# A change to a kernel

A Trainium2 kernel in raw Bass. Each change is traced through the code before it is run; then its result is given, and at the end why.

## The inputs

From the reference program:

~~~python
D_MODEL = 1024
BATCH = 1
SEQ = 256
DEPTH = 2
D_FF = 2816
FFN_RESID = 0.5
EPS = 1e-6
GM_WIDTH = 512
GM_GROUPS = 4
GM_GROUP_DIM = GM_WIDTH // GM_GROUPS
GM_CHUNK = 128
MLA_HEADS = 8
MLA_Q_RANK = 384
MLA_KV_RANK = 256
MLA_NOPE = 64
MLA_ROPE = 32
MLA_QK_DIM = MLA_NOPE + MLA_ROPE
MLA_V = 64
MLA_WIDTH = MLA_HEADS * MLA_V
ROPE_THETA = 10000.0
Q_BLOCK = 128
SSD_HEADS = 8
SSD_HEAD_DIM = 64
SSD_INNER = SSD_HEADS * SSD_HEAD_DIM
SSD_GROUPS = 2
SSD_STATE = 128
SSD_CONV = 4
SSD_CHUNK = 128
SSD_CONV_DIM = SSD_INNER + 2 * SSD_GROUPS * SSD_STATE
N_BRANCH = 3
BRANCH_WIDTH = 512
IN_WIDTHS = (2 * GM_WIDTH, MLA_Q_RANK, MLA_KV_RANK, MLA_ROPE, SSD_INNER, SSD_CONV_DIM, SSD_HEADS, N_BRANCH * D_MODEL)
IN_COLS = sum(IN_WIDTHS)
IN_OFFSETS = tuple(int(v) for v in np.cumsum(IN_WIDTHS)[:-1])
GRID_W = 64
CTX_LEN = 256
N_MIXERS = 4
MIX_RET, MIX_NAT, MIX_POOL, MIX_SWA = 0, 1, 2, 3
N_RET = len(range(MIX_RET, DEPTH, N_MIXERS))
NEG_INF = -1e30
ROPE_BASE = 10000.0
def setup_inputs(seed=0):
    out = dict(first_inputs(seed))
    for name, value in second_inputs(seed + 1).items():
        if name != "x":
            out[name + "_2"] = value
    return out
def setup_inputs(seed=0):
    import zlib
    import numpy as np
    out = dict(_drawn_inputs(seed))
    spreads = {}
    factors = {'gm_v_norm': 7.884,
     'mla_q_norm': 8.0,
     'mla_kv_norm': 6.185,
     'mla_q_gain': 8.0,
     'mla_k_gain': 8.0,
     'ssd_conv_b': 3.112,
     'b_mod_2': 6.347,
     'norm_g_2': 8.0,
     'ret_gn_g_2': 8.0,
     'nat_rpb_2': 64.0,
     'final_norm_g_2': 8.63}
    for name, (base, spread) in spreads.items():
        noise = np.random.default_rng([zlib.crc32(name.encode()), seed]).standard_normal(out[name].shape)
        drawn = base * np.exp(spread * noise) if base else spread * noise
        out[name] = jnp.asarray(drawn.astype(out[name].dtype))
    for name, factor in factors.items():
        out[name] = (out[name] * factor).astype(out[name].dtype)
    return out
~~~

## The kernel

This version passes the check below. Parts that the changes do not touch are left out, as marked.

~~~python
from contextlib import ExitStack
import concourse.bass as bass
from concourse import mybir
F32 = mybir.dt.float32
F32R = mybir.dt.float32r
I32 = mybir.dt.int32
ALU = mybir.AluOpType
ACT = mybir.ActivationFunctionType
AX = mybir.AxisListType.X
P = 128
D = 1024
KD = D // P
# ... lines 13 to 27 left out
RINGS = {"all": ALL, "short": SHORT, "long": LONG, "turned": TURNED, "values": VALUES, "pairs": PAIRS, "downs": DOWNS,
         "turns": TURNS, "mods": MODS, "params": PARAMS}
NRAW = 3
NSPLIT = 4
SLAB = 2048
PART = SLAB // 2
GATES_OF = {("g1", 0): 0, ("g1", 1): 1}
BEHIND_DOWN = {("mx", 0), ("mx", 1), ("f1", 1), ("f2", 0), ("f2", 1), ("g2", 0), ("g1", 0), ("r",), ("g1", 1), ("n",), ("last",)}
# ... lines 36 to 42 stand in the diff
def last_tile(name):
    return 3 if NEXT_T[name] == 512 else 1
def scaled_by(name, t):
    if name in (("f1", 0), ("last",)) or t != last_tile(name):
        return (("dve", 0, 512), ("act", 512, 512))
    return (("dve", 0, 256), ("dve", 256, 256), ("dve", 512, 256), ("act", 768, 256))
def scaled_part(name, t, k):
    return [c <= k * P < c + n for _, c, n in scaled_by(name, t)].index(True)
def tile_order(name, T):
    return (2, 3, 0, 1) if name == ("g1", 0) else tuple(range(T // P))
PARTS = 9
MOD_PARTS = {("f1", 0): (0, 1), ("f2", 0): (2, 3), ("f1", 1): (4, 5), ("f2", 1): (6, 7),
             ("g1", 0): (8, 9, 10), ("g2", 0): (11, 12, 13), ("g1", 1): (14, 15, 16, 17)}
# ... lines 56 to 62 left out
C_IDENT, C_U, C_CAUSAL, C_ONES, C_NAT, C_FREQ, C_FLIP, C_END = (
# ... lines 64 to 68 left out
KINDS = {
    "pe": {"projected": "xbc dtp zp uvp cqp ckvp gp bp qp kvp wop rqp rkp rvp rgp rwp nqp nkp nvp nwp",
           "turned": "turn ty xst bt wst qkt cols modtp", "scores": "sc rap", "probs_turned": "ptp nptp", "neighbour_scores": "nsp",
           "attended": "op nop rop", "scan_sums": "csb csp cbp spp", "scan_out": "yd stp yo"},
    "act": {"projection_kept": "xr z uv cq ckv xs btok q kv rqc rkc rv rg Y0 nq nk nv gate_rows",
            "columns_hi": "xv xh yh qkT pT rah", "gate_row": "grow", "parameters": "sincos lge alog scc_half scc", "mod_rows": "modrow",
            "lows_kept": "glow ulow", "probs": "pr npr", "probs_kept": "npT", "attended_hi": "yna", "scan": "cv dte expE expc st wexp", "squares": "ssa xn qkq"},
    "dve": {"parameters": "cols_copied angles lgx lg ctx_ready modc", "columns_hi": "xhv", "columns_lo": "xT yT ral rvl", "attended_lo": "yn",
# ... lines 77 to 79 left out
            "residual": "X X3 sgg nt Y Yg", "mean_square": "ms", "gate_cols": "gcol", "norm_cols": "aff wT", "sums_kept": "gsum usum"},
    "pool": {"rstd": "rstd", "three_heads": "Yg X3", "padding": "xr0", "keys_rope": "kpe", "bias": "nbias"},
# ... lines 82 to 84 left out
class Ledger:
    def __init__(self, nc, ctx, known):
        self.nc, self.ctx, self.known = nc, ctx, known
        self.events, self.count, self.sems = {}, {}, {}
        self.bank_of, self.freed, self.params = {}, {}, 16
# ... lines 90 to 101 left out
    def all_params(self):
        return self.known.params if self.known else 16
# ... lines 104 to 108 left out
    def inc(self, stage, *key, also=(), frees=None):
        name = f"{self.name}_{KIND.get((self.name, stage), stage)}"
        n = self.l.count[name] = self.l.count.get(name, 0) + 1
        for event in ((stage, *key), *also):
            self.l.events[event] = (name, n)
        if frees is not None:
            self.l.freed[frees] = (name, n)
        return self.l.sem(name), 1
    def at(self, *event):
        return self.l.value(event)
# ... lines 119 to 121 left out
    def add(self, key, src, kt, n, by_columns=False):
# ... lines 123 to 132 left out
class Modulation:
    def __init__(self, slabs, w):
        self.halves, self.loads, self.steps, self.sums, self.rows, self.turns, self.columns = [], {}, {}, {}, {}, {}, {}
        for name, parts in MOD_PARTS.items():
            first, base = slabs.index[name, "gate", 0], len(self.halves)
            point = [mod_point(name, len(parts), i) for i in range(KD * len(parts))]
            for i, at in enumerate(point):
                c, k = parts[i // KD], i % KD
                q = base + i // 2
                if k % 2 == 0:
                    l, part = divmod(c, PARTS)
                    src = w["w_mod_2"][l][P * k:P * k + 2 * P, D * part:D * part + D]
# ... lines 145 to 154 left out
    def rows(m, k0, kt, c0, n):
        return m[k0 * P:(k0 + kt) * P, c0:c0 + n].rearrange("(k p) n -> p k n", p=P)
# ... lines 157 to 207 left out
        for i, part in enumerate("qk"):
            s.add(("r" + part, h), rows(m, 0, KD, 1024 * i + 256 * h, 256), KD, 256, by_columns=True)
        for i, part in enumerate("vg"):
# ... lines 211 to 217 left out
    for i, part in enumerate("qk"):
# ... lines 219 to 227 left out
def build(nc, w, consts, out, known):
    slabs = plan(w)
    mods = Modulation(slabs, w)
    with ExitStack() as ctx:
# ... lines 232 to 246 left out
        X = place("X", [P, 4, D])
        cols = place("cols", [P, 4, P])
# ... lines 249 to 272 left out
        rowt = arena("rowt", [P, 4, P], 24 * KB)
# ... lines 274 to 331 left out
        Y = arena("Y", [P, 4, D], 54 * KB)
        rt = arena("rt", [P, 2, 512], 70 * KB)
        gbm = arena("gbm", [P, 2, D], 30 * KB)
# ... lines 335 to 347 left out
        ident = cst[:, C_IDENT:C_IDENT + P]
        upper = cst[:, C_U:C_U + P]
        ones = cst[:, C_ONES:C_ONES + P]
        banks = ctx.enter_context(nc.psum_tensor("bank", [P, BANKS, 512], F32))
        bank = [banks[:, i, :] for i in range(BANKS)]
# ... lines 353 to 355 left out
        def unit(*key):
            return bank[L.known.bank_of[key]] if L.known else bank[0]
# ... lines 358 to 363 left out
        def col(table, row, n=1):
# ... lines 365 to 385 left out
        ROWS = (114, 104, 88, 72)
# ... lines 387 to 389 left out
        def stripe(t, n, l):
            return t[:, l, n * 512:(n + 1) * 512]
        def mirrored(a):
            return a.rearrange("p (a c) -> p a c", c=64)[:, :, ::-1]
        def view(tile, key):
            _, _, kt, n, _ = slabs.items[slabs.index[key]]
            return tile[:, 0:kt * n].rearrange("p (k n) -> p k n", n=n)
        def part_views(key, part):
            i = slabs.part_index[key, part]
            _, _, k0, kt, c0, n = slabs.parts[i]
            src = view(raw[slabs.index[key] % NRAW], key)[:, k0:k0 + kt, c0:c0 + n]
            hi, lo = (t[i % NSPLIT][:, 0:kt * n].rearrange("p (k n) -> p k n", n=n) for t in (whi, wlo))
            return src, hi, lo
# ... lines 403 to 412 left out
        def _(sp):
            e = Signals(L, "sp")
            def slab_range(a, b):
                for s in range(a, b):
                    key, src, _, _, _ = slabs.items[s]
                    if s >= NRAW:
                        old, _, _, _, parts = slabs.items[s - NRAW]
                        sp.wait_ge(*e.at("hi", old, parts - 1))
# ... lines 421 to 433 left out
            for t in range(2):
                sp.dma_start(X[:, t, :], w["x"][0, t * P:(t + 1) * P, :]).then_inc(L.sem(f"x{t}_landed"), 16)
# ... lines 436 to 438 left out
            dst, src = next(row_loads())
            sp.dma_start(dst, src).then_inc(L.sem("gains_landed"), 16)
# ... lines 441 to 443 left out
            sp.dma_start(X[:, 2:4, :], w["ctx_2"][0].rearrange("(t p) n -> p t n", p=P)).then_inc(L.sem("ctx_landed"), 16)
# ... lines 445 to 453 left out
        def _(pe):
            e = Signals(L, "pe")
            def new(*key, ring="all"):
                u = RINGS[ring][L.units[ring] % len(RINGS[ring])]
                L.units[ring] += 1
                L.bank_of[key] = u
                if u in L.held:
                    pe.wait_ge(*L.reader_of(L.held[u]))
                L.held[u] = key
                return bank[u]
# ... lines 464 to 486 left out
            def split_ready(key, part):
                pe.wait_ge(*e.at("hi", key, part))
                pe.wait_ge(*e.at("lo", key, part))
                return part_views(key, part)[1:]
            def feature_major_arriving(key, T, units, xh, xl, norm, ring):
                w = {0: split_ready(key, 0)}
                held = [new(*u, ring=ring) for u in units]
                for k in range(KD):
                    pe.wait_ge(*e.at("xT", norm, k))
                    for mc in range(2):
# ... lines 497 to 503 left out
                        if k == KD - 1:
                            also = [("used", key, mc)]
                            if len(units) == 2 or mc == 1:
                                m.then_inc(*e.inc(*units[mc % len(units)], also=also))
                            else:
                                m.then_inc(*e.inc(*also[0]))
# ... lines 510 to 515 left out
            def feature_pairs(key, u, norm=None):
                w, ps = {}, {}
                def begun(mc):
                    pe.wait_ge(*e.at("hi", key, mc))
                    w[mc] = part_views(key, mc)[1:]
                    ps[mc] = new(*u, mc, ring="pairs")
                if norm:
                    order = [(0, 0), (0, 1), (1, 0), (1, 1)] + [(mc, k) for k in range(2, KD) for mc in range(2)]
# ... lines 524 to 529 left out
                for mc in range(2):
# ... lines 531 to 539 left out
                    else:
                        m.then_inc(*e.inc(*u, also=[("used", key, mc)]))
            def feature_major(key, T, units, xh, xl, norm=None, ring="all"):
# ... lines 543 to 546 left out
                for mc in range(2):
# ... lines 548 to 554 left out
                    if T == 512 or mc == 1:
                        m.then_inc(*e.inc(*units[u], also=[("used", key, mc)]))
# ... lines 557 to 559 left out
            def rows_by(key, name, ps, xh, xl, k0, total, parts=None, hidden=None, norm=None, ring="all"):
                tiles = sorted(ps)
                for part in parts or range(slabs.items[slabs.index[key]][4]):
# ... lines 563 to 567 left out
                    for t in tiles:
# ... lines 569 to 575 left out
                        if last:
                            m.then_inc(*e.inc(*name, t, also=[("used", key, part)] if t == tiles[-1] else []))
# ... lines 578 to 581 left out
            def rows_by_tile(keys, name, ps, xh, xl, k0, total, ring="all", ahead_of_tile=lambda t: None):
                tiles = sorted(ps)
                for t in tiles:
# ... lines 585 to 588 left out
                    for key in keys:
                        for part in range(slabs.items[slabs.index[key]][4]):
# ... lines 591 to 599 left out
                            if k == total:
                                m.then_inc(*e.inc(*name, t, also=used))
# ... lines 602 to 611 left out
            def turn_in(name, T):
                order, ps = tile_order(name, T), []
                if name == ("g1", 0):
                    groups = order[:2], order[2:3], order[3:]
                else:
                    groups = (order[:-1], order[-1:]) if name in BEHIND_DOWN else (order,)
                for tiles in groups:
                    for half in range(2):
                        ks = range(4 * half, 4 * half + 4)
                        if len(ps) < KD:
                            ps += [new("turn", name, k, ring="turns" if T == 256 or name == ("g1", 0) else "all") for k in ks]
                        for t in tiles:
                            if half == 0 and t in (order[0], order[-1]):
                                o = order[-1] * P
                                for _ in range(KEEP_BUSY[name][0 if t == order[0] else 1]):
                                    pe.transpose(ps[0][:, o:o + P], ident, ident)
                            for k in ks:
                                pe.wait_ge(*e.at("xn", name, t, scaled_part(name, t, k)))
                                for _ in range(1 + (KEEP_BUSY[name][2] if t == order[-1] and k == KD - 1 else 0)):
                                    m = pe.transpose(ps[k][:, t * P:(t + 1) * P], xn[:, t, k * P:(k + 1) * P], ident)
                                if t == order[-1]:
                                    m.then_inc(*e.inc("turn", name, k))
            def turn_y(name, src, chunks, T, ready, ring="all"):
                per = 512 // T
                for u in range((chunks + per - 1) // per):
                    ps = new("ty", name, u, ring=ring)
                    for j in range(per):
# ... lines 639 to 641 left out
                        for t in tiles_of(T):
                            pe.wait_ge(*e.at(*ready, t))
                            m = pe.transpose(ps[:, j * T + t * P:j * T + (t + 1) * P],
                                             src[:, t, c * P:(c + 1) * P], ident)
                    m.then_inc(*e.inc("ty", name, u))
            def gate_row(l):
                pe.wait_ge(*e.at("gcol", l))
                ps = new("growp", l)
                m = pe.transpose(ps[0:48, 0:P], gcol, ident)
                m.then_inc(*e.inc("growp", l))
            def ffn(name, T):
                turn_in(name, T)
                L.units["pairs"] = 0
                if name == ("g1", 0):
                    L.units["all"] = 0
                for g in range(GROUPS):
                    for half, part in enumerate(("gate", "up")):
                        if g == 9 and half == 1 and name in GATES_OF:
                            gate_row(GATES_OF[name])
                        first = name if g + half == 0 else None
                        if T == 256:
                            feature_pairs((name, part, g), (part, name, g), first)
                        else:
                            feature_major((name, part, g), T, [(part, name, g, i) for i in range(2)], *xT[T], norm=first)
                        if name == ("f1", 0) and g + half == 0:
# ... lines 667 to 670 left out
                ring = "downs" if T == 256 else "all"
                for n in range(2):
                    ps = dict.fromkeys(tiles_of(T))
                    k0 = 0
                    for d in range(6 if n == 0 else 4):
                        k0 = rows_by((name, "down", n, d), ("down", name, n), ps, *hv, k0, KF,
# ... lines 677 to 695 stand in the diff
                nm = ("mx", l)
                def project(name, units, norm=None, ring="all"):
                    token_major([((name, l), 0), ((name, l), 1)], units, range(2), *xT[256], norm=norm, ring=ring)
                def gate_banks(br, n):
                    return {t: new("gp", l, br, n, t, ring="long" if br else "all") for t in range(2)}
                def gate_part(br, n, ps, part):
# ... lines 702 to 709 left out
                def scan_sums(c):
                    pe.wait_ge(*e.at("daU", l, c))
                    for h2 in range(2):
                        ps = new("csb", l, c, h2, ring="values" if c else "all")
                        m = pe.matmul(ps[:, :], ones, E_[:, 4 * h2:4 * h2 + 4, :], start=True, stop=True)
                        m.then_inc(*e.inc("csb", l, c, h2))
                    ps = new("csp", l, c, ring="turned" if c else "all")
# ... lines 717 to 719 left out
                    ps = new("cbp", l, c, ring="turned" if c else "all")
# ... lines 721 to 724 left out
                def scan_inside(c):
                    pe.wait_ge(*e.at("MT", l, c))
                    ps = new("yd", l, c, ring="short" if c else "all")
# ... lines 728 to 731 left out
                def head_turned(h):
# ... lines 733 to 735 left out
                    ps = new("qkt", l, h, ring="short")
                    for i in range(2):
                        for t in range(2):
                            m = pe.transpose(ps[0:QK, 256 * i + t * P:256 * i + (t + 1) * P],
                                             qk[:, t, 8 * i + h, :], ident)
                    m.then_inc(*e.inc("qkt", l, h))
                def attention(i):
                    if -1 <= i < HEADS - 1:
                        head_turned(i + 1)
                    if 0 <= i < HEADS:
                        h = i
                        pe.wait_ge(*e.at("qkT", l, h))
                        ps, a = new("sc", l, h, ring="short"), qkT[h % 3]
# ... lines 749 to 751 left out
                    if 1 <= i <= HEADS:
                        h = i - 1
                        pe.wait_ge(*e.at("pr", l, h))
                        ps = new("ptp", l, h, ring="short")
                        for j in range(3):
                            m = pe.transpose(ps[:, j * P:(j + 1) * P], pr[:, h % 2, j * P:(j + 1) * P], ident)
# ... lines 758 to 783 left out
                for k in range(2):
                    wh, wl = split_ready(("kv", l), k)
                    for n, t in ps:
                        m = mm3(ps[n, t][:, :], ckTh[:, k, t * P:(t + 1) * P], ckTl[:, k, t * P:(t + 1) * P],
                                wh[:, 0, n * 512:(n + 1) * 512], wl[:, 0, n * 512:(n + 1) * 512], k == 0, k == 1)
                        if k == 1:
                            also = [("used", ("kv", l), 1)] if n + t == 2 else []
                            m.then_inc(*e.inc("kvp", l, n, t, also=also))
# ... lines 792 to 974 left out
            def pair_attended(p):
# ... lines 976 to 980 left out
                ps = new("nop", p, ring="values")
# ... lines 982 to 990 left out
            for i in range(2, 20):
# ... lines 992 to 995 left out
                if i == 17:
                    pe.wait_ge(*e.at("yn", 3))
                    nw[0] = {t: new("nwp", 0, t, ring="short") for t in range(2)}
                    rows_by((("nw", 0), 0), ("nwp", 0), nw[0], *xT[256], 0, 8)
                if i == 18:
                    nw[1] = {t: new("nwp", 1, t, ring="short") for t in range(2)}
# ... lines 1002 to 1008 left out
            ffn(("g2", 1), 256)
        FIRST = {(f, l): ((f, l), "gate", 0) for f in ("f1", "f2", "g1", "g2") for l in range(DEPTH)}
# ... lines 1011 to 1013 left out
        def first_slab(until, name):
            if name in FIRST:
                until(slabs.part_index[FIRST[name], 1])
# ... lines 1017 to 1028 left out
                ahead(until, (name, "down", n, d))
        @block.scalar
        def _(act):
            e = Signals(L, "act")
            split = [0]
            def until(s):
                while split[0] <= min(s, len(slabs.parts) - 1):
# ... lines 1036 to 1042 stand in the diff
                    if i >= NSPLIT:
                        act.wait_ge(*e.at("used", *slabs.parts[i - NSPLIT][0:2]))
                    nc.scalar.activation(hi, src, ACT.Copy).then_inc(*e.inc("hi", key, part))
            A = nc.scalar.activation
            squared = []
            def squares(name, t, n):
                act.wait_ge(*e.at("X", name, t, n))
                if squared:
                    act.wait_ge(*e.at(*squared[-1]))
                squared.append(("ssa", name, t, n))
                A(junk_a[:, :], stripe(X, n, t), ACT.Square, scale=D ** -0.5,
                  accum_out=small[:, 4 * n + t:4 * n + t + 1]).then_inc(*e.inc("ssa", name, t, n))
            def first_squares(name, T):
                for t in range(T // P):
                    if squared_on_act(name, t):
                        squares(name, t, 0)
            def norm(name, T):
                def scaled(t):
                    act.wait_ge(*e.at("rstd", name, t))
                    if name == ("last",):
                        act.wait_ge(*e.at("by_gain", t))
                        A(fo[:, t, OUT[1]], fo[:, t, OUT[1]], ACT.Copy, scale=small[:, 8 + t:9 + t])\
                            .then_inc(*e.inc("out_row", t, 1))
                        return
                    for i, (engine, c, n) in enumerate(scaled_by(name, t)):
                        if engine == "act":
                            A(xn[:, t, c:c + n], X[:, t, c:c + n], ACT.Copy, scale=small[:, 8 + t:9 + t])\
# ... lines 1070 to 1081 stand in the diff
                if name == ("f1", 0):
                    squares(name, 1, 1)
                    for t in order:
                        scaled(t)
                    return
                for t in order:
                    if name == ("g1", 0) and t == 2:
                        act.wait_ge(*e.at("used", (("f2", 1), "down", 1, 3), 1))
                    if scales and name in BEHIND_DOWN:
                        scaled(scales.pop())
                    if t % 2 and (name, t) != (("g1", 0), 3):
                        squares(name, t, 1)
                    if scales:
                        scaled(scales.pop())
                    scales.append(t)
                first_slab(until, name)
                scaled(scales.pop())
            def turned(name, T, gain, bias):
                xTh = xT[T][0]
                act.wait_ge(*e.at("aff", name))
                if not bias:
                    for k in range(KD):
# ... lines 1104 to 1111 stand in the diff
                    for who in range(T // 256):
                        m = A(xn[:, 2 * who:2 * who + 2, k * P:(k + 1) * P],
                              unit("turn", name, k)[:, 256 * who:256 * who + 256].rearrange("p (t c) -> p t c", c=P),
                              ACT.Identity, scale=gain(k, who), bias=bias(k, who))
                    m.then_inc(*e.inc("xv", name, k, frees=("turn", name, k)))
            def turned_y(name, chunks, T, dst, gain=None):
                per = 512 // T
# ... lines 1119 to 1129 left out
            def mod_rows(name, at):
                if (name, at) in mods.rows:
# ... lines 1132 to 1134 left out
                    if name == ("g2", 0):
# ... lines 1136 to 1146 left out
            def short_hidden(name):
# ... lines 1148 to 1150 left out
                for g in range(GROUPS):
# ... lines 1152 to 1157 left out
                    if name == ("f1", 0):
# ... lines 1159 to 1166 left out
            def ffn(name, T, nxt):
                if T == 256:
                    short_hidden(name)
                for g in range(GROUPS if T == 512 else 0):
                    for i in range(2):
# ... lines 1172 to 1174 left out
                        if (g * (T // 256) + i) >= 2:
                            g2, i2 = divmod(g * (T // 256) + i - 2, T // 256)
                            act.wait_ge(*e.at("hidden", name, g2, i2))
# ... lines 1178 to 1202 left out
            def parameters(g):
                if g == 0:
                    act.wait_ge(*e.at("cols_copied", 2))
                    A(scc[:, :, 0], cols[:, 2, CC:CC + 8], ACT.Silu).then_inc(*e.inc("scc_half", 0))
                    A(scc[:, :, 1], cols[:, 2, CC + 8:CC + 16], ACT.Silu).then_inc(*e.inc("scc"))
# ... lines 1208 to 1376 left out
            for dst, src in list(row_loads())[1:GAIN_LOADS]:
                act.dma_start(dst, src).then_inc(L.sem("norms_landed"), 16)
# ... lines 1379 to 1405 left out
            def first_rows(n):
                for t in range(4):
                    act.wait_ge(*e.at("rwp", 0, n, t))
                    A(stripe(Y, n, t), unit("rwp", 0, n, t)[:, :], ACT.Copy).then_inc(*e.inc("Y0", n, t, frees=("rwp", 0, n, t)))
# ... lines 1410 to 1497 left out
            for n in range(2):
                for half in range(2):
                    ahead(until, (("nv", n), half))
                for t in range(4):
                    act.wait_ge(*e.at("nvp", n, t))
                    A(stripe(nv, n, t), unit("nvp", n, t)[:, :], ACT.Copy).then_inc(*e.inc("nv", n, t, frees=("nvp", n, t)))
# ... lines 1504 to 1510 left out
            first_squares(("g2", 1), 256)
            block_two_ffn("g2", 1, 2, 256, ("last",))
            norm(("last",), 256)
        @block.vector
        def _(dve):
# ... lines 1516 to 1522 left out
            def until(s):
                while split[0] <= min(s, len(slabs.parts) - 1):
                    key, part = slabs.parts[split[0]][0:2]
                    split[0] += 1
                    src, hi, lo = part_views(key, part)
                    dve.wait_ge(*e.at("hi", key, part))
                    nc.vector.tensor_tensor(lo, src, hi.bitcast(F32), ALU.subtract).then_inc(*e.inc("lo", key, part))
            V = nc.vector
            TT, TS, STT = V.tensor_tensor, V.tensor_scalar, V.scalar_tensor_tensor
            def sumsq(dst, a, junk):
                return V.tensor_tensor_reduce(junk, a, a, 1.0, 0.0, ALU.mult, ALU.add, dst)
            def rstd_asked(name, src, n, width):
                TS(src, src, 1.0 / width, EPS, ALU.mult, ALU.add).then_inc(*e.inc("ms", name))
            def rstd(name, src, n, width):
                rstd_asked(name, src, n, width)
                dve.wait_ge(*e.at("rstd", name))
            def squares(name, t, n):
                dve.wait_ge(*e.at("X", name, t, n))
                a = stripe(X, n, t)
                link(V.tensor_tensor_reduce(junk_v[:, :], a, a, 1.0 / D, 0.0, ALU.mult, ALU.add,
                                            small[:, 4 * n + t:4 * n + t + 1]))
            def first_squares(name, T):
                for t in range(T // P):
                    if not squared_on_act(name, t):
                        squares(name, t, 0)
            def mean_square(name, t):
                if squared_on_act(name, t):
                    dve.wait_ge(*e.at("ssa", name, t, 1))
                STT(small[:, t:t + 1], small[:, t:t + 1], EPS, small[:, 4 + t:5 + t], ALU.add, ALU.add)\
                    .then_inc(*e.inc("ms", name, t))
            def context_squares():
                nm = ("g1", 0)
                dve.wait_ge(L.sem("ctx_landed"), 16)
                V.memset(small[:, 2:4], 0.0).then_inc(*e.inc("ctx_ready", also=[
                    ("X", nm, t, n) for t in (2, 3) for n in range(2)]))
                dve.wait_ge(*e.at("ctx_ready"))
                for n in range(2):
                    squares(nm, 2, n)
                for t in (2, 3):
                    mean_square(nm, t)
            def norm(name, T, rows=None, tiles=4):
                def scaled(t):
                    if t % 2 and (name, t) != (("g1", 0), 3) and name not in (("g2", 0), ("f1", 0)):
                        mean_square(name, t)
                    dve.wait_ge(*e.at("rstd", name, t))
                    for i, (engine, c, n) in enumerate(scaled_by(name, t)):
                        if engine == "dve":
                            TS(xn[:, t, c:c + n], X[:, t, c:c + n], small[:, 8 + t:9 + t], None, ALU.mult)\
# ... lines 1571 to 1584 stand in the diff
                    first_slab(until, name)
                    return
                if name == ("f1", 0):
                    squares(name, 0, 1)
                    for t in order:
                        mean_square(name, t)
                    dve.wait_ge(*e.at("first_cols"))
                    V.tensor_copy(cols[:, 0, 0:16], unit("first_cols")[:, 0:16])\
                        .then_inc(*e.inc("cols_copied", "first", also=[("aff", name)], frees=("first_cols",)))
# ... lines 1594 to 1602 stand in the diff
                    if name == ("g1", 0) and t == 2:
                        dve.wait_ge(*e.at("used", (("f2", 1), "down", 1, 3), 1))
                    if scales and name in BEHIND_DOWN:
                        scaled(scales.pop())
                    if rows and t < tiles:
                        rows(t)
                    if t % 2 == 0 and t < tiles:
                        squares(name, t, 1)
                        mean_square(name, t)
                    if scales:
                        scaled(scales.pop())
                    scales.append(t)
                scaled(scales.pop())
                if T == 512:
                    first_slab(until, name)
            def turned(name, T, gain, bias):
                xTh, xTl = xT[T]
                if bias:
# ... lines 1621 to 1625 left out
                    for k in range(KD):
                        dve.wait_ge(*e.at("xv", name, k))
                        V.tensor_copy(tc(xTh, k), xn[:, 0:T // P, k * P:(k + 1) * P]).then_inc(*e.inc("xhv", name, k))
# ... lines 1629 to 1631 left out
                    first_slab(until, name)
                    return
                for k in range(KD):
# ... lines 1635 to 1637 left out
                    if k == (1 if name[0] == "mx" else KD - 1):
                        first_slab(until, name)
# ... lines 1640 to 1657 left out
            def mod_half(name, at, who):
                for c, k, q in mods.steps.get((name, at), ()):
# ... lines 1660 to 1668 left out
                    if who:
                        m.then_inc(*e.inc("mod_step", c, k, also=[("mod_read", q)] if k % 2 else []))
                if who:
                    mod_columns(name, at)
            def mod_steps(name, at):
                for c, k, q in mods.steps.get((name, at), ()):
# ... lines 1675 to 1684 left out
                    m.then_inc(*e.inc("mod_step", c, k, also=[("mod_read", q)] if k % 2 else []))
# ... lines 1686 to 1743 left out
            def ffn(name, T, l=0, j=0, whos=(), nxt=None):
# ... lines 1745 to 1769 left out
                def rows(t, n=1):
                    dve.wait_ge(*e.at("down", name, n, t))
                    ps = unit("down", name, n, t)
                    if not whos:
                        STT(stripe(X, n, t), ps[:, :], 0.5, stripe(X, n, t), ALU.mult, ALU.add)\
                            .then_inc(*e.inc("X", nxt, t, n, frees=("down", name, n, t)))
                    else:
                        dve.wait_ge(*e.at("gb", name))
                        TT(sg[:, t % 2, :], ps[:, :], stripe(gb, n, t // 2), ALU.mult)\
                            .then_inc(*e.inc("sgg", name, n, t, frees=("down", name, n, t)))
                        dve.wait_ge(*e.at("sgg", name, n, t))
                        TT(stripe(X, n, t), sg[:, t % 2, :], stripe(X, n, t), ALU.add)\
                            .then_inc(*e.inc("X", nxt, t, n))
                for n in range(2):
                    for d in range(6):
                        down_ahead(until, name, n, d)
                        mod_steps(name, 22 + 6 * n + d)
                        if n == 1 and d == 1:
                            first_squares(nxt, NEXT_T[nxt])
                            if nxt == ("g1", 0):
                                context_squares()
                    if n == 0:
                        for t in tiles_of(T):
                            rows(t, 0)
                return rows
            def columns(i):
# ... lines 1796 to 1803 stand in the diff
                link(TS(a, cst[:, C_FREQ:C_FREQ + 16], bsum[:, 4 + t:5 + t], None, ALU.mult))
                link(TS(r, a, 1.0 / TWO_PI, None, ALU.mult))
                link(TS(r, r, 12582912.0, None, ALU.add))
                link(TS(r, r, -12582912.0, None, ALU.add))
                for c in (TP1, TP2, TP3):
                    link(STT(a, r, -c, a, ALU.mult, ALU.add))
                link(TS(cs16[:, t, 1, :], a, -1.0, None, ALU.mult))
# ... lines 1811 to 1813 left out
            def log1p(x, s, y, q):
                link(TS(s, x, 2.0, None, ALU.add))
                link(V.reciprocal(s, s))
# ... lines 1817 to 1823 left out
            def parameters(g):
# ... lines 1825 to 1827 left out
                elif g == 1:
                    dve.wait_ge(L.sem("small_landed"), L.all_smalls())
                    link(V.tensor_copy(bsum[:, 4:6], bsum[:, 0:2].bitcast(I32)))
# ... lines 1831 to 1848 left out
            gain1 = lambda row: (lambda k, who: col(0, row + k))
# ... lines 1850 to 1854 left out
            def mixers(l, rows):
# ... lines 1856 to 1875 left out
                def convolution(i):
                    dve.wait_ge(*e.at("xr", l, i))
                    for tap in range(4):
                        for ch in (2 * i, 2 * i + 1):
                            wc = col(1, CVW + 32 * l + 8 * tap + ch)
                            src = xr[:, ch, tap:tap + 256]
# ... lines 1882 to 1944 left out
                def merge(br, n):
                    for t in range(2):
# ... lines 1947 to 1952 left out
                        else:
# ... lines 1954 to 1956 left out
                            TT(stripe(merged, n, t), tmp[:, t, :], stripe(merged, n, t), ALU.add)\
                                .then_inc(*e.inc("merged", l, br, n, t, also=[("mg", l, n, t)] if br == 2 else []))
# ... lines 1959 to 1961 left out
                def scan_differences(c):
# ... lines 1963 to 1968 left out
                    V.tensor_copy(csc, unit("csp", l, c)[:, 0:16]).then_inc(*e.inc("csc", l, c, frees=("csp", l, c)))
# ... lines 1970 to 1974 left out
                    for h2 in range(2):
# ... lines 1976 to 1978 left out
                        m.then_inc(*e.inc("diff_half", l, c, h2, also=[("diff", l, c)], frees=("csb", l, c, h2)))
# ... lines 1980 to 2014 left out
                def attention(i, key, part):
# ... lines 2016 to 2027 left out
                    if 2 <= i < HEADS + 2:
# ... lines 2029 to 2034 left out
                        m.then_inc(*e.inc("yb_head", l, h, also=[("yb", l, 0), ("yb", l, 1)], frees=("op", l, h)))
# ... lines 2036 to 2132 left out
                def rows(t, n=1):
                    dve.wait_ge(*e.at("wop", l, n, t))
                    TT(stripe(X, n, t), unit("wop", l, n, t)[:, :], stripe(X, n, t), ALU.add)\
                        .then_inc(*e.inc("X", ("f2", l), t, n, frees=("wop", l, n, t)))
# ... lines 2137 to 2167 left out
            def rotated(part, dst, h):
# ... lines 2169 to 2181 left out
                m.then_inc(*e.inc("rope", h, part, also=[("rqk", h)], frees=("r" + part + "p", h, 0)))
                L.freed[("r" + part + "p", h, 1)] = L.events[("rope", h, part)]
                dve.wait_ge(*e.at("rope", h, part))
            def decays(h):
                if h:
                    dve.wait_ge(*e.at("ra", h - 1, 2))
                V.tensor_scalar(WX[:, :, 1, :], dist, 0.0, lgs[:, 2, h:h + 1], ALU.max, ALU.mult)
                link(V.tensor_scalar(wtmp[:, :, 1, :], dist, 0.0, lgs[:, 4, 4 + h:5 + h], ALU.min, ALU.mult))
# ... lines 2190 to 2203 left out
            def normalised(h):
                for t in range(5):
                    if t < 4:
                        o = 144 + 16 * (t % 2)
                        dve.wait_ge(*e.at("rop", h, t))
                        link(V.bn_stats(small[:, o:o + 6], unit("rop", h, t)[:, :]))
                        link(V.bn_aggr(small[:, o + 6:o + 8], small[:, o:o + 6]))
# ... lines 2211 to 2221 left out
                turned_y(("r", h), 4, 512, *rY(h), lambda c: col(1, GN + 4 * h + c))
            def row(h, t, n):
                dve.wait_ge(*e.at("rwp", h, n, t))
                dve.wait_ge(*(e.at("Y0", n, t) if h == 1 else e.at("Y", h - 1, n, t)))
                TT(stripe(Y, n, t), unit("rwp", h, n, t)[:, :], stripe(Y, n, t), ALU.add)\
                    .then_inc(*e.inc("Y", h, n, t, frees=("rwp", h, n, t)))
# ... lines 2228 to 2233 stand in the diff
                    .then_inc(*e.inc("Yg", 3, n, t, frees=("rwp", 3, n, t)))
                dve.wait_ge(*e.at("Yg", 3, n, t))
                gated(t, n, "X", ("g2", 0))
            for h in range(4):
                rotated("q", rq, h)
                if h == 1:
# ... lines 2240 to 2255 left out
                if h > 1:
                    for t in range(4):
                        row(h - 1, t, 0)
                if h:
# ... lines 2260 to 2263 left out
                    for t in range({1: 0, 2: 4, 3: 2}[h]):
                        row(h - 1, t, 1)
                    turned_out(h)
            for t in range(2, 4):
                row(2, t, 1)
# ... lines 2269 to 2273 left out
            rows = block_two_ffn("g2", 0, 2, 512, (0, 1), ("g1", 1), rows)
            rows = block_two_ffn("g1", 1, 0, 512, (0, 1), ("n",), rows)
# ... lines 2276 to 2283 left out
            def step(i):
                if i < 16:
# ... lines 2286 to 2288 left out
                    for s in range(2):
                        dve.wait_ge(*e.at("nsp", i, s))
                        m = V.tensor_reduce(small[:, o + s:o + s + 1], unit("nsp", i, s)[:, 256:512], AX, ALU.max)
# ... lines 2292 to 2298 left out
                if 1 <= i < 17:
                    o = 128 + 16 * ((i - 1) % 4)
                    dve.wait_ge(*e.at("npr", i - 1, 1))
                    V.reciprocal(small[:, o + 6:o + 8], small[:, o + 4:o + 6]).then_inc(*e.inc("nrs", i - 1))
# ... lines 2303 to 2326 left out
            def rows(t, n=1):
                dve.wait_ge(*e.at("nwp", n, t))
                dve.wait_ge(*e.at("gb", ("n",)))
                if n or t:
                    dve.wait_ge(*e.at("X", ("g2", 1), (t + 1) % 2, n if t else 0))
                TT(nt[:, :], unit("nwp", n, t)[:, :], stripe(gbn, n, 0), ALU.mult).then_inc(*e.inc("nt", n, t, frees=("nwp", n, t)))
                dve.wait_ge(*e.at("nt", n, t))
                TT(stripe(X, n, t), stripe(X, n, t), nt[:, :], ALU.add).then_inc(*e.inc("X", ("g2", 1), t, n))
# ... lines 2335 to 2354 left out
            dve.wait_ge(*e.at("X", nm, 1, 1))
# ... lines 2356 to 2359 left out
        def _(pool):
            e = Signals(L, "pool")
            minus_half = bsum[:, 8:9]
            def rstd(name, dst, src, n):
                pool.wait_ge(*e.at("ms", name))
                nc.gpsimd.tensor_tensor(dst, src, minus_half.to_broadcast([P, n]), ALU.pow).then_inc(*e.inc("rstd", name))
# ... lines 2366 to 2370 left out
            def small_loads():
                n = 0
                def first(dst, src):
                    pool.dma_start(dst, src).then_inc(L.sem("small_landed"), 16)
# ... lines 2375 to 2396 left out
            for dst, src in loads:
                pool.dma_start(dst, src).then_inc(L.sem("params_landed"), 16)
            L.params = 16 * len(loads)
            norm(("f1", 0), 256)
            small_loads()
            for l in range(DEPTH):
                if l:
                    norm(("f1", l), 256)
# ... lines 2405 to 2409 left out
                pool.wait_ge(*e.at("modtp", MOD_PARTS["f1", l][-1]))
# ... lines 2411 to 2430 left out
            norm(("g1", 0), 512)
            gate_rows_out(0)
            gate(("g1", 0), gb, 0, 0, 2, ("up", ("g1", 0), GROUPS - 1, 1))
            norm(("r",), 512)
            pool.dma_start(rcst[:, :], consts["rcst"]).then_inc(L.sem("rcst_landed"), 16)
            for h in range(4):
                if h == 3:
                    gate(("r",), gbm, 0, 1, 2, ("ra", 3, 2))
                for t in range(4):
                    o = 144 + 16 * (t % 2)
                    rstd(("ro", h, t), small[:, o + 8:o + 9], small[:, o + 7:o + 8], 1)
            def three_heads(t, n):
                y, x = stripe(Y, n, t), stripe(X, n, t)
                pool.wait_ge(*e.at("Y", 2, n, t))
                nc.gpsimd.tensor_tensor(y, y, stripe(gbm, n, t // 2), ALU.mult).then_inc(*e.inc("Yg", 2, n, t))
# ... lines 2446 to 2454 stand in the diff
            gate_rows_out(1)
            gate(("g1", 1), gb, 1, 0, 2, ("up", ("g1", 1), GROUPS - 1, 1))
            norm(("n",), 512)
            rpb = w["nat_rpb_2"]
            after = [("nqp", 3), ("nkp", 1, 1), ("nkp", 3, 1), ("nvp", 0, 3)]
            for q4 in range(4):
# ... lines 2461 to 2472 left out
            norm(("g2", 1), 256)
            gate(("g2", 1), gb, 1, 2, 1, ("up", ("g2", 1), GROUPS - 1))
            pool.wait_ge(*e.at("gsum", ("g2", 1), GROUPS - 1))
# ... lines 2476 to 2484 left out
def constants():
# ... lines 2486 to 2494 left out
    first = np.clip(c - 8, 0, 48)
    k = np.arange(64)
    inside = (k[None, :] >= first[:, None]) & (k[None, :] < first[:, None] + 16)
# ... lines 2498 to 2509 left out
def kernel(**inputs):
# ... lines 2511 to 2526 left out
    _, ledger = written(None)
    nc, _ = written(ledger)
    r = _run(nc, [arrays], core_ids=[0])
    return r.results[0]["out_dram"]
~~~

## The check

Each version is built for the chip and then run in the instruction-level simulator with its race detector on. The run must end, and the outputs must be finite and agree with the reference within bounds. A version can fail by a data race, a semaphore race, a deadlock, NaN or inf, wrong values, a read of memory that it has not written, or a refusal by the build. The simulator fills memory that was never written with NaN and refuses most reads of bytes that still belong to an earlier tile.

## Change 1, to the kernel above

~~~diff
--- before.py
+++ after.py
@@ -36,7 +36,7 @@
 NEXT_T = {("mx", 0): 256, ("f1", 1): 256, ("mx", 1): 256, ("f2", 0): 256, ("f2", 1): 256, ("g1", 0): 256, ("r",): 512,
           ("g2", 0): 512, ("g1", 1): 512, ("n",): 512, ("g2", 1): 256, ("last",): 256}
 KEEP_BUSY = {("mx", 0): (0, 8, 3), ("mx", 1): (0, 8, 3), ("f2", 0): (0, 10, 0), ("f2", 1): (0, 10, 0), ("f1", 1): (0, 8, 2),
-             ("g1", 0): (0, 0, 10), ("r",): (0, 6, 10), ("g2", 0): (0, 5, 10), ("g1", 1): (0, 6, 10), ("n",): (0, 6, 10),
+             ("g1", 0): (0, 0, 10), ("r",): (0, 6, 10), ("g2", 0): (0, 0, 10), ("g1", 1): (0, 6, 10), ("n",): (0, 6, 10),
              ("g2", 1): (14, 6, 0), ("f1", 0): (8, 2, 0)}
 def squared_on_act(name, t):
     return t % 2 == 1 or name == ("g2", 0)
@@ -677,19 +677,19 @@
                                      hidden=(lambda k: ("hidden", name, k // 2, T // 256 - 1)) if n == 0 else None, ring=ring)
                         mod_sums(name, 22 + 6 * n + d, T)
                 rows_by_tile([(name, "down", 1, d) for d in (4, 5)], ("down", name, 1), ps, *hv, k0, KF, ring=ring)
-            def turn_rows(i):
-                ps = new("cols", i, ring="params")
-                m = pe.transpose(ps[:, 0:ROWS[i]], rowt[0:ROWS[i], i, :], ident[0:ROWS[i], 0:ROWS[i]])
-                m.then_inc(*e.inc("cols", i))
             def turn_parameters():
                 pe.wait_ge(L.sem("cst_landed"), 16)
                 pe.wait_ge(L.sem("params_landed"), L.all_params())
                 pe.wait_ge(L.sem("norms_landed"), 16 * (GAIN_LOADS - 1))
+                ps = new("cols", ring="params")
                 for i in (1, 2, 3, 0):
-                    turn_rows(i)
+                    m = pe.transpose(ps[:, i * P:i * P + ROWS[i]], rowt[0:ROWS[i], i, :], ident[0:ROWS[i], 0:ROWS[i]])
+                    m.then_inc(*e.inc("cols", i))
             pe.wait_ge(L.sem("ident_landed"), 16)
+            first_columns = new("first_cols")
+            for _ in range(12):
+                pe.transpose(first_columns[:, P:2 * P], ident, ident)
             pe.wait_ge(L.sem("gains_landed"), 16)
-            first_columns = new("first_cols")
             m = pe.transpose(first_columns[:, 0:16], rowt[0:16, 0, :], ident[0:16, 0:16])
             m.then_inc(*e.inc("first_cols"))
             def mixers(l):
@@ -1036,7 +1036,7 @@
                     i = split[0]
                     key, part = slabs.parts[i][0:2]
                     split[0] += 1
-                    if i == 0:
+                    if i < 2:
                         continue
                     src, hi, _ = part_views(key, part)
                     act.wait_ge(*arrival(key))
@@ -1070,12 +1070,13 @@
                                 .then_inc(*e.inc("xn", name, t, i))
                 order, scales = tile_order(name, T), []
                 if name == ("g2", 0):
-                    for t in order:
-                        if t >= 2:
-                            scaled(t - 2)
-                        if t == 3:
-                            scaled(2)
-                        squares(name, t, 1)
+                    squares(name, 0, 1)
+                    squares(name, 1, 1)
+                    scaled(0)
+                    squares(name, 2, 1)
+                    scaled(1)
+                    squares(name, 3, 1)
+                    scaled(2)
                     first_slab(until, name)
                     scaled(3)
                     return
@@ -1104,8 +1105,6 @@
                         act.wait_ge(*e.at("turn", name, k))
                         A(xTh[:, k, :], unit("turn", name, k)[:, 0:256], ACT.Copy, scale=gain(k, 0))\
                             .then_inc(*e.inc("xh", name, k))
-                        if name == ("f1", 0) and k == 2:
-                            first_slab(until, name)
                     return
                 for k in range(KD):
                     act.wait_ge(*e.at("turn", name, k))
@@ -1571,14 +1570,15 @@
                                 .then_inc(*e.inc("xn", name, t, i))
                 order, scales = tile_order(name, T), []
                 if name == ("g2", 0):
-                    for t in order:
-                        if t >= 2:
-                            scaled(t - 2)
-                        if t == 3:
-                            mean_square(name, 2)
-                        rows(t)
-                        if t in (1, 2):
-                            mean_square(name, t - 1)
+                    rows(0)
+                    rows(1)
+                    mean_square(name, 0)
+                    rows(2)
+                    mean_square(name, 1)
+                    scaled(0)
+                    scaled(1)
+                    mean_square(name, 2)
+                    rows(3)
                     scaled(2)
                     mean_square(name, 3)
                     scaled(3)
@@ -1594,9 +1594,10 @@
                     for t in order:
                         scaled(t)
                     key = slabs.items[0][0]
-                    src, hi, _ = part_views(key, 0)
                     dve.wait_ge(*arrival(key))
-                    V.tensor_copy(hi, src).then_inc(*e.inc("hi", key, 0))
+                    for part in range(2):
+                        src, hi, _ = part_views(key, part)
+                        V.tensor_copy(hi, src).then_inc(*e.inc("hi", key, part))
                     dve.wait_ge(*e.at("cols_copied", "first"))
                     return
                 for t in order:
@@ -1796,8 +1797,8 @@
                 dve.wait_ge(*e.at("cols", i))
                 also = [("aff", (n, l)) for n in ("f1", "mx", "f2") for l in range(DEPTH)][1:] if i == 0 else []
                 first = 16 if i == 0 else 0
-                V.tensor_copy(cols[:, i, first:ROWS[i]], unit("cols", i)[:, first:ROWS[i]])\
-                    .then_inc(*e.inc("cols_copied", i, also=also, frees=("cols", i)))
+                V.tensor_copy(cols[:, i, first:ROWS[i]], unit("cols")[:, i * P + first:i * P + ROWS[i]])\
+                    .then_inc(*e.inc("cols_copied", i, also=also, frees=("cols",) if i == 0 else None))
             def angles(t):
                 a = cs16[:, t, 0, :]
                 r = small[:, 144:160]
@@ -2228,6 +2229,13 @@
             def gated(t, n, stage, key):
                 TT(stripe(X, n, t), stripe(X, n, t), stripe(Y, n, t), ALU.add).then_inc(*e.inc(stage, key, t, n))
             def rows(t, n=1):
+                if n == 1 and t < 2:
+                    row(3, t, n)
+                    dve.wait_ge(*e.at("Y", 3, n, t))
+                    TT(stripe(Y, n, t), stripe(Y, n, t), stripe(gbm, n, t // 2), ALU.mult).then_inc(*e.inc("Yg", 3, n, t))
+                    dve.wait_ge(*e.at("Yg", 3, n, t))
+                    gated(t, n, "X", ("g2", 0))
+                    return
                 dve.wait_ge(*e.at("rwp", 3, n, t))
                 dve.wait_ge(*e.at("X3", "r", t, n))
                 TT(stripe(Y, n, t), unit("rwp", 3, n, t)[:, :], stripe(gbm, n, t // 2), ALU.mult)\
@@ -2446,9 +2454,10 @@
                 pool.wait_ge(*e.at("Yg", 2, n, t))
                 nc.gpsimd.tensor_tensor(x, x, y, ALU.add).then_inc(*e.inc("X3", "r", t, n))
             pool.wait_ge(*e.at("gb", ("r",)))
-            for n in range(2):
-                for t in range(4):
-                    three_heads(t, n)
+            for t in range(4):
+                three_heads(t, 0)
+            for t in (3, 2):
+                three_heads(t, 1)
             norm(("g2", 0), 512)
             gate(("g2", 0), gb, 0, 2, 2, ("up", ("g2", 0), GROUPS - 1, 1))
             norm(("g1", 1), 512)
~~~

### Trace

1. The hunks, in order.
- `KEEP_BUSY[("g2",0)]` goes from (0,5,10) to (0,0,10): five filler transposes fewer in `turn_in`.
- PE `turn_parameters`: one `new("cols", ring="params")` replaces four; table i lands at columns `i*P : i*P+ROWS[i]`. Twelve filler transposes go into `first_columns[:, P:2*P]`, ahead of the `gains_landed` wait.
- ACT `until`: skips parts 0 and 1.
- ACT `norm(("g2",0))`: `squares` and `scaled` reordered.
- ACT `turned`: `first_slab` at `("f1",0)`, k == 2 removed.
- DVE `norm(("g2",0))`: `rows`, `mean_square`, `scaled` reordered.
- DVE `("f1",0)`: writes `hi` for parts 0 and 1 of slab 0.
- DVE `columns`: reads `unit("cols")` at `i*P + first`, frees the bank only at i == 0.
- DVE retention `rows`: a new path for n == 1, t < 2, on `Y`, `X`, `gbm`, events `Y`, `Yg`, `X`.
- Pool: `three_heads` drops (0,1) and (1,1), runs (3,1), (2,1).

2. Filler transposes. `first_columns[:, P:2*P]` is columns 128 to 255, 128 partitions, fp32, inside one bank. `ident` is covered by `pe.wait_ge(L.sem("ident_landed"), 16)`. DVE reads columns 0:16 of that bank only after `dve.wait_ge(*e.at("first_cols"))`, raised by the last transpose, and matmuls complete in program order. The fillers are done by then. The fillers removed from `turn_in` carried neither wait nor increment; the wait on `xn` sits in the loop below them and stays.

3. The shared `cols` bank, shapes. With `ROWS = (114, 104, 88, 72)` the writes are: i=1 columns 128:232, i=2 256:344, i=3 384:456, i=0 0:114. All end below 512 and are disjoint. DVE reads the same ranges, with 16:114 for i=0. Every column read is written. A transpose does not accumulate here, so clearing the written-bits of the bank harms no data.

4. The shared `cols` bank, ordering. PE issues four transposes back to back, each with `m.then_inc(*e.inc("cols", i))`, and no wait between them. `cols` is of kind "turned", so if the counter stands at c before, the events are i=1 at c+1, i=2 at c+2, i=3 at c+3, i=0 at c+4. DVE's `columns(i)` opens with `dve.wait_ge(*e.at("cols", i))`, unchanged.
- `columns(1)` waits for c+1 and reads columns 128:232 on all 128 partitions.
- The transposes for i=2, 3, 0 then still write columns 256:344, 384:456, 0:114 of the same bank, also on all 128 partitions, since the input `rowt[0:ROWS[i], i, :]` has 128 columns.

Does any wait hold those writes back, or hold the read until c+4? PE has none in the loop. DVE waits only on its own i. Before the change each i had its own unit from `new("cols", i, ring="params")`, and `new` waits for a bank's last reader before it reuses the bank, so c+1 covered every write to the unit being read. Now it covers one of four.

5. Is disjointness of columns enough? The Trainium skill, "PSUM — Partial Sum Buffer", states that a TensorE write and a VectorE read on one bank and quadrant collide even on disjoint columns, and that guarding must go by bank and quadrant, not by address. All four quadrants are shared here. The calls to `columns` are left out. The line `frees=("cols",) if i == 0 else None` releases the bank at i == 0, which is sound only with `columns(0)` as the last reader. In that order the first copy, for i in 1, 2 or 3, has waited for at most c+3 and is unordered with the write of i=0. Were `columns(0)` first, the bank would be freed ahead of three reads, which that release would not cover. A DVE wait on a "turned" value of c+4 or more before the first copy would close this, and the printed lines hold none. This is a PSUM bank conflict.

6. Parts 0 and 1 of the split. ACT skips both; DVE writes `hi` for both after `dve.wait_ge(*arrival(key))`, into `whi[0]` and `whi[1]` (NSPLIT = 4, first use, no `used` wait due). `e.inc("hi", key, part)` on DVE records the event under a DVE semaphore, and `split_ready`, DVE's `until` and SP's `sp.wait_ge(*e.at("hi", old, parts - 1))` look it up by key. For slab 0, with two parts as `FIRST` implies, SP waits on part 1's copy, which follows part 0's on DVE's FIFO queue. DVE's `lo` waits on `hi` for its own part. The removed ACT `first_slab` only produced part 1 and its `arrival` wait; the next `until` runs 0 and 1 as `continue` and starts at part 2 with its own `arrival`. Nothing is lost.

7. The `("g2",0)` norm, looking for a cycle. ACT: sq0, sq1, sc0, sq2, sc1, sq3, sc2, sc3, the same sequence the old loop gave. DVE: rows0, rows1, ms0, rows2, ms1, sc0, sc1, ms2, rows3, sc2, ms3, sc3.
- ms0 needs ACT sq0, which needs X(0,1) from rows0: met.
- ms1 needs sq1, from rows1: met.
- ACT sc0 needs rstd0, from ms0. DVE sc0 and sc1 need rstd0 and rstd1.
- ms2 needs sq2, behind ACT sc0 and rows2: met before rows3.
- sq3 needs rows3 and ACT sc1 (rstd1 from ms1); ms3 follows.

Pool's `norm(("g2",0))` comes after six `three_heads` calls, which need `("Y",2,n,t)` from DVE rows issued before this norm (`row(2, t, 1)` for t in 2, 3). rows2 needs X3(2,1) and rows3 needs X3(3,1); Pool makes both without waiting on the norm. Each `mean_square` runs once per t. The chain has no cycle.

8. The new `rows` path, t = 0 and 1, n = 1. `row(3,t,1)` waits on `("rwp",3,1,t)` and `("Y",2,1,t)`; the latter comes from `range({1: 0, 2: 4, 3: 2}[h])` at h = 3, t = 0, 1. It adds head 3 and frees the bank. The multiply waits on `("Y",3,n,t)`, the add on `("Yg",3,n,t)`. The value is X + (Y2 + head 3)·gbm, equal to the old X + Y2·gbm + head 3·gbm up to rounding. Pool no longer touches these stripes. Who orders the read of `gbm`? The new path has no wait on `("gb",("r",))`, but the n = 0 rows wait on `("X3","r",t,0)`, which Pool raises after `pool.wait_ge(*e.at("gb", ("r",)))`. The n = 0 calls are in left-out lines; ACT's `first_squares` needs their `X` events. With them ahead on DVE, `gbm` is ordered. Operands: one PSUM input at most, on DVE, legal.

9. Weighing. Steps 2, 3, 6, 7 and 8 close. Step 4 and 5 leave DVE's first `tensor_copy` out of the `cols` bank unordered with PE's later transposes into the same bank and quadrants. It arises in the parameter phase of the first block, before any of the `("g2",0)` changes run, and no printed wait covers it. The remaining doubt is an unprinted DVE wait on a later "turned" count. The forecast is a data race in the form of a PSUM bank conflict.

Verdict before the run: it fails with a data race (chance of passing: 22 in 100).

### Result

The version failed with a data race.

~~~text
PsumBankConflict: PSUM bank conflict (core 0): DVE READ(bank) and the earlier PE WRITE(bank) both use PSUM bank 6, partitions 0-31, and nothing orders them: the earlier instruction is PE instruction #75 and engine DVE is only synchronized with PE instructions through #72.
Prior Instruction I-1634 :  PE Matmult out=[dt.float32@bank_set+3072:[[4096, 128], [1, 114]]] in=[dt.float32@cst_60_set:[[592, 114], [1, 114]], dt.float32@rowt_78_set:[[512, 114], [1, 128]]] start_tensor_calc=True stop_tensor_calc=True is_transpose=True tile_size=(128, 128) tile_position=(0, 0)  update:S[pe_turned]++1
Current Instruction I-24831 : DVE TensorCopy wait:S[pe_turned]>=9 out=[dt.float32@cols_62_set+128:[[512, 128], [1, 104]]] in=[dt.float32@bank_set+3200:[[4096, 128], [1, 104]]]  update:S[dve_parameters]++1
~~~

## Trying a fix

Steps 4 and 5 found this: the DVE copy of table 1 waits for `pe_turned` 9, PE #72, while PE #75 writes table 0 into bank 6. The count for table 0, 12, covers all four transposes, so `columns` must wait for it; the shared bank stays.

~~~diff
--- before.py
+++ after.py
@@ -1795,5 +1795,5 @@
                 return rows
             def columns(i):
-                dve.wait_ge(*e.at("cols", i))
+                dve.wait_ge(*e.at("cols", 0))
                 also = [("aff", (n, l)) for n in ("f1", "mx", "f2") for l in range(DEPTH)][1:] if i == 0 else []
                 first = 16 if i == 0 else 0
~~~

PE issues table 0 last, and matmuls complete in order, so its count orders every write to the bank before any copy. The PE loop waits for no copy, so the later wait closes no cycle. Two risks remain: the release at `i == 0` is sound only if `columns(0)` is called last, which is likely but left out, and the reordered `("g2", 0)` phase has not yet been checked. Both look smaller than the fault removed. Chance of passing: 87 in 100.

The patched version passed the check.

The run confirms that waiting for table 0's count orders the copies behind all four writes; the patched version was not run on a chip. The patch cures the fault and leaves the rest of the change as it was. It gives up any overlap of copies with later transposes, which the shared bank forbids. The counts for tables 1 to 3 now serve no wait in `columns`. That `columns(0)` comes last is a guess at left-out lines.

## Why change 1 failed

The rule is from the Trainium skill, "PSUM — Partial Sum Buffer": two engines that access one bank and quadrant at the same time collide whatever their columns, so guards go by bank and quadrant. Before the change, `new("cols", i, ring="params")` took a unit per table, so each table's own count was enough. A chip would be harmed too when the accesses overlap: the same page reports `PSUM_COLLISION`, status 1004 and mostly wrong data for the reader.

The trace in hindsight. The forecast was right. Steps 4 and 5 decided it, and they hold. Step 7 is false where it calls ACT's new order the same as the old loop's: the old loop ran `scaled(2)` before `squares(name, 3, 1)`, and the new code runs it after. This did not bear on the verdict. Step 5 rested on the left-out `columns` calls; the message shows that no later "turned" wait stood before the copy. Steps 6 and 8 leaned on left-out lines (`arrival`, the slab's part count, the n = 0 rows). The patched version keeps those hunks, and the check raised nothing on them. The trace named no second fault, and the run of the patched version showed none.

To carry over. When several PE outputs are merged into one PSUM bank, check that each VectorE or ScalarE access to it is ordered, before or after, against every PE write to that bank and quadrant, not only against the write of its own columns.
